# A change to a kernel

A Trainium2 kernel in Tile. Each change is traced through the code before it is run; then its result is given, and at the end why.

## The inputs

From the reference program:

~~~python
D_MODEL = 2048
BATCH = 1
SEQ = 256
DEPTH = 2
CHUNK = 64
N_META = 16
DN_ALPHA = (2 * DEPTH) ** 0.25
DN_BETA = (8 * DEPTH) ** -0.25
LN_EPS = 1e-5
RMS_EPS = 1e-6
S5_WIDTH = D_MODEL // 2
S5_GROUP = 16
S5_GROUPS = S5_WIDTH // S5_GROUP
S5_STATE = 64
MLA_HEADS = D_MODEL // 256
MLA_NOPE = 128
MLA_ROPE = 64
MLA_V = 128
MLA_Q_RANK = D_MODEL // 4
MLA_KV_RANK = D_MODEL // 8
ROPE_BASE = 10000.0
Q_BLOCK = 128
L0_IN = S5_WIDTH + MLA_Q_RANK + MLA_KV_RANK + MLA_ROPE
L0_MIX = S5_WIDTH + MLA_HEADS * MLA_V
SSD_INNER = 2 * D_MODEL
SSD_HEAD_DIM = 64
SSD_HEADS = SSD_INNER // SSD_HEAD_DIM
SSD_GROUPS = 8
SSD_HPG = SSD_HEADS // SSD_GROUPS
SSD_STATE = 128
SSD_CONV = 4
SSD_BLOCK = 128
SSD_CONV_DIM = SSD_INNER + 2 * SSD_GROUPS * SSD_STATE
L1_IN = SSD_INNER + SSD_CONV_DIM + SSD_HEADS
FFN_HIDDEN = -(-(8 * D_MODEL) // (3 * 256)) * 256
kernel_name = "hybrid_s5_mla_ssd_deepnorm_encoder"
_first_inputs = setup_inputs
_narrow_inputs = setup_inputs
~~~

The reference program's inputs, by name, type and shape:

~~~text
x: float32 [1, 256, 2048]
meta_tokens: float32 [16, 2048]
l0_w_in: float32 [2048, 1856]
l0_s5_log_dt: float32 [64]
l0_s5_a_re: float32 [64, 64]
l0_s5_a_im: float32 [64, 64]
l0_s5_b_re: float32 [64, 64, 16]
l0_s5_b_im: float32 [64, 64, 16]
l0_s5_c_re: float32 [64, 16, 64]
l0_s5_c_im: float32 [64, 16, 64]
l0_s5_d: float32 [1024]
l0_s5_w_glu: float32 [1024, 1024]
l0_mla_q_norm: float32 [512]
l0_mla_w_uq: float32 [512, 1536]
l0_mla_kv_norm: float32 [256]
l0_mla_w_ukv: float32 [256, 2048]
l0_w_out: float32 [2048, 2048]
l0_ln1_g: float32 [2048]
l0_ln1_b: float32 [2048]
l0_ffn_w_gate: float32 [2048, 5632]
l0_ffn_w_up: float32 [2048, 5632]
l0_ffn_w_down: float32 [5632, 2048]
l0_ln2_g: float32 [2048]
l0_ln2_b: float32 [2048]
l1_w_in: float32 [2048, 10304]
l1_conv_w: float32 [4, 6144]
l1_conv_b: float32 [6144]
l1_dt_bias: float32 [64]
l1_a_log: float32 [64]
l1_d: float32 [64]
l1_norm_g: float32 [4096]
l1_w_out: float32 [4096, 2048]
l1_ln1_g: float32 [2048]
l1_ln1_b: float32 [2048]
l1_ffn_w_gate: float32 [2048, 5632]
l1_ffn_w_up: float32 [2048, 5632]
l1_ffn_w_down: float32 [5632, 2048]
l1_ln2_g: float32 [2048]
l1_ln2_b: float32 [2048]
~~~

## The kernel

This version passes the check below. Parts that the changes do not touch are left out, as marked.

~~~python
import math
import numpy as np
import concourse.bass as bass
import concourse.tile as tile
from concourse import mybir
F32 = mybir.dt.float32
F32R = mybir.dt.float32r
I32 = mybir.dt.int32
AF = mybir.ActivationFunctionType
ALU = mybir.AluOpType
AX = mybir.AxisListType
PSUM = bass.MemoryType.PSUM
DRAM = bass.MemoryType.DRAM
P = 128
N = 272
NM = 16
NS = 256
D = 2048
DT = 16
KC = 8
ALPHA = 4.0 ** 0.25
LN_EPS = 1e-5
RMS_EPS = 1e-6
SCALE = 192.0 ** -0.5
NHT = 44
HH = 22
def seq_rows(ms, ks, first=0):
    s = [(m, k) for k in ks for m in ms[:first]]
    for m in ms[first:]:
        s += [(m, k) for k in ks]
    return s
KS = list(range(8, 16)) + list(range(8))
PRE = (3, 1, 1, 1, 1, 1, 2)
NPRE = sum(PRE)
def seq_pre(ms, ks):
    s, i = [], 0
    for n in PRE:
        s += [(m, k) for k in ks for m in ms[i:i + n]]
        i += n
    return s + seq_rows(ms[i:], ks)
SEQ = {
# ... lines 42 to 68 left out
VEC = {}
# ... lines 70 to 77 left out
NVEC = _c
class Trunk:
    def __init__(self, tc, A, out, dbg=None):
        self.tc, self.nc, self.A, self.out = tc, tc.nc, A, out
        self.dbg = dbg or {}
        self.uid = 0
    def dump(self, key, ap):
        if key in self.dbg:
            self.nc.sync.dma_start(self.dbg[key], ap)
    def weights(self, name):
        nc, src = self.nc, self.A["w_" + name]
        cache = {}
        def get(i):
            c = i // KC
            if c not in cache:
                cache.clear()
                st = self.wst.tile([P, KC * P], F32, tag="st", name=f"st_{name}_{c}")
# ... lines 95 to 98 left out
                hi = self.whl.tile([P, KC * P], F32R, tag="hi", name=f"hi_{name}_{c}")
                lo = self.whl.tile([P, KC * P], F32R, tag="lo", name=f"lo_{name}_{c}")
# ... lines 101 to 109 left out
    def linear(self, name, rhs, evac, n, pre=None, wide=False):
        nc = self.nc
        seq = SEQ[name]
        before = set(list(dict.fromkeys(m for m, _ in seq))[:NPRE]) if pre else set()
# ... lines 114 to 120 left out
        for i, (m, k) in enumerate(seq):
# ... lines 122 to 127 left out
            if m not in ps:
                ps[m] = self.turn[0].tile([P, 512], F32, tag="mm", name=f"mm_{name}_{m}")
# ... lines 130 to 140 left out
            if wide and nn == NS:
                nc.tensor.matmul(ps[m].rearrange("p (a b) -> p a b", a=2), lhsT=wh, rhs=x2, start=st, stop=False)
                nc.tensor.matmul(o, lhsT=wl, rhs=xh, start=False, stop=left[m] == 0)
            else:
                nc.tensor.matmul(o, lhsT=wh, rhs=xh, start=st, stop=False)
                nc.tensor.matmul(o, lhsT=wh, rhs=xl, start=False, stop=False)
                nc.tensor.matmul(o, lhsT=wl, rhs=xh, start=False, stop=left[m] == 0)
            if left[m] == 0:
                t = ps.pop(m)
# ... lines 150 to 152 left out
                if m not in before:
                    evac(m, o)
                    continue
                done.append((m, o))
                if len(done) < groups[0]:
                    continue
# ... lines 159 to 168 left out
    def merged(self, t, p, q):
        if q is None:
            return p
        self.nc.scalar.copy(t, q)
        self.nc.vector.tensor_tensor(t, t, p, op=ALU.add)
        return t
    def split(self, hi, lo, src):
        self.nc.scalar.copy(hi, src)
        self.nc.vector.tensor_tensor(lo, src, hi, op=ALU.subtract)
    @staticmethod
    def tok(n):
        return (68, 4) if n == N else (128, 2)
    def colsum(self, o, terms, ones, n):
        nc = self.nc
        tn, nt = self.tok(n)
        for i in range(nt):
            for j, t in enumerate(terms):
                last = nc.tensor.matmul(o[:, i:i + 1], lhsT=t[:, tn * i:tn * i + tn], rhs=ones[:, 0:1],
                                        start=j == 0, stop=j == len(terms) - 1)
        return last
    def spread(self, pool, ps, r, n):
        nc = self.nc
        tn, nt = self.tok(n)
        d = pool.tile([P, N], F32, tag="diag", bufs=1, name="diag")[:tn, :n]
        nc.vector.tensor_tensor(d.rearrange("p (a b) -> p a b", b=tn),
                                self.ident[:tn, :tn].unsqueeze(1).to_broadcast([tn, nt, tn]),
                                r.unsqueeze(2).to_broadcast([tn, nt, tn]), op=ALU.mult)
        o = ps.tile([P, 512], F32, tag="s", name="spread")[:, :n]
        nc.tensor.matmul(o, lhsT=self.ones[:tn, :], rhs=d, start=True, stop=True)
        return o
    def rsqrt(self, pool, v, n, act, e=None):
        nc = self.nc
        tn, nt = self.tok(n)
        r = pool.tile([P, 4], F32, tag="rs_r", bufs=2, name="rs_r")[:tn, :nt]
        t = pool.tile([P, 4], F32, tag="rs_t", bufs=2, name="rs_t")[:tn, :nt]
# ... lines 204 to 209 left out
        for _ in range(3 if e is not None else 0):
# ... lines 211 to 214 left out
        for _ in range(0 if e is not None else 1 if act else 3):
# ... lines 216 to 219 left out
    def rms(self, pool, ps, sq, w, n, e=None):
        nc = self.nc
        tn, nt = self.tok(n)
        c = ps.tile([P, 512], F32, tag="s", name="rms_c")[:tn, :nt]
        self.colsum(c, sq, self.ones, n)
        v = pool.tile([P, 4], F32, tag="rs_v", bufs=2, name="rs_v")[:tn, :nt]
        nc.vector.tensor_scalar(v, c, 1.0 / w, RMS_EPS, op0=ALU.mult, op1=ALU.add)
        return self.spread(pool, ps, self.rsqrt(pool, v, n, False, e), n)
    def vec(self, name, i):
        o, w = VEC[name]
        return self.vecs[:, o + i:o + i + 1]
    def ln_begin(self, pool, ps, xs, g=None, b=None, hx=None, late=0, tag=None):
        n = xs[0].shape[-1]
        if hx is not None:
            for j, v in ((N, g), (N + 1, b)):
                v = self.vecs[:, VEC[v][0]:VEC[v][0] + DT]
                self.split(hx[:, :, 0, j], hx[:, :, 1, j], v)
        return dict(pool=pool, ps=ps, xs=xs, n=n, g=g, b=b, hx=hx, late=late, tag=tag)
    def ln_pre(self, st, i):
        nc, x, g = self.nc, st["xs"][i], self.vec(st["g"], i)
        hi, lo = (st["hx"][:, i, c, N - st["n"]:N] for c in range(2))
        nc.scalar.activation(hi, x, AF.Identity, scale=g)
        nc.vector.scalar_tensor_tensor(lo, x, g, hi, op0=ALU.mult, op1=ALU.subtract)
    def ln_fix(self, st, t, p):
        nc, n = self.nc, st["n"]
        w = p.shape[-1] - 2
        c = self.res.tile([P, 2], F32, tag="ln_wc", bufs=4, name="ln_wc")
        nc.scalar.copy(c, p[:, w:w + 2])
        nc.vector.tensor_tensor(t[:, :w], p[:, :w], st["r"][:, n - w:n], op=ALU.mult)
        nc.vector.scalar_tensor_tensor(t[:, :w], st["nm"][:, n - w:n], c[:, 0:1], t[:, :w], op0=ALU.mult, op1=ALU.add)
        nc.scalar.activation(t[:, :w], t[:, :w], AF.Identity, bias=c[:, 1:2])
        return t[:, :w]
# ... lines 252 to 274 left out
    def ln_sums(self, st, i, x):
        nc, pool, n, xs = self.nc, st["pool"], st["n"], st["xs"]
        if i == 0:
            kp = st["ps"].tile([P, 512], F32, tag="s", name="ln_kp")[:, :n]
            nc.tensor.matmul(kp, lhsT=self.ones_first, rhs=x, start=True, stop=True)
            for key in ("k", "s1", "s2"):
                tag, bufs = st["tag"] or ("ln_" + key, 1)
                st[key] = pool.tile([P, N], F32, tag=tag, bufs=bufs, name="ln_" + key)[:, :n]
            if st["hx"] is None:
                st["m3"] = st["ps"].tile([P, 512], F32, tag="s", name="lo_m3")[0:3, :NS]
            nc.scalar.copy(st["k"], kp)
            nc.vector.tensor_tensor(x, x, st["k"], op=ALU.subtract)
            nc.scalar.activation(st["s2"], x, AF.Square)
            return
        q = pool.tile([P, N], F32, tag="ln_q", bufs=3, name="ln_q")[:, :n]
# ... lines 290 to 293 left out
        if i < DT - 2 or st["hx"] is not None:
            (nc.vector if i % 2 else nc.gpsimd).tensor_tensor(st["s1"], xs[0] if i == 1 else st["s1"], x, op=ALU.add)
            nc.gpsimd.tensor_tensor(st["s2"], st["s2"], q, op=ALU.add)
        tn, nt = self.tok(n)
        if st["hx"] is not None:
            if i == DT - 1:
                st["c"] = st["ps"].tile([P, 512], F32, tag="s", name="ln_c")[:tn, :16]
                st["mb"] = st["ps"].tile([P, 512], F32, tag="s", name="ln_mb")[:, :n]
                self.colsum(st["c"][:, 0:nt], [st["s1"]], self.ones_model, n)
                self.colsum(st["c"][:, 8:8 + nt], [st["s2"]], self.ones_model, n)
                nc.tensor.matmul(st["mb"], lhsT=self.ones_model, rhs=st["s1"], start=True, stop=True)
            return
        if i < DT - 2:
# ... lines 307 to 309 left out
        if i == DT - 2:
            st["c"] = st["ps"].tile([P, 512], F32, tag="s", name="ln_c")
        last = i == DT - 1
        o = 16 if last else 0
        c1, c2 = st["c"][:tn, o:o + nt], st["c"][:tn, o + 8:o + 8 + nt]
        a, b = ([x], [q]) if last else ([st["s1"], x], [st["s2"], q])
        self.colsum(c1, a, self.ones_model, n)
        self.colsum(c2, b, self.ones_model, n)
        for j, t in enumerate(a):
            nc.tensor.matmul(st["m3"], lhsT=self.ones_model[:, 0:3], rhs=t, start=not last and j == 0, stop=last)
        if last:
            st["b1"], st["b2"] = c1, c2
        else:
            st["a"] = pool.tile([P, 16], F32, name="ln_a")[:tn]
            nc.scalar.copy(st["a"][:, 0:nt], c1)
            nc.scalar.copy(st["a"][:, 8:8 + nt], c2)
            nc.scalar.activation(pool.tile([P, 1], F32, name="ln_pre"), st["a"][:, 8:9], AF.Sqrt)
    def ln_end(self, st):
        nc, pool, n = self.nc, st["pool"], st["n"]
        tn, nt = self.tok(n)
        sq = pool.tile([P, 4], F32, tag="rs_s", name="ln_sq")[:tn, :nt]
        v = pool.tile([P, 4], F32, tag="rs_v", bufs=2, name="ln_v")[:tn, :nt]
        if st["hx"] is None:
            mu = pool.tile([P, 4], F32, tag="rs_m", name="ln_mu")[:tn, :nt]
            nc.vector.tensor_tensor(mu, st["b1"], st["a"][:, 0:nt], op=ALU.add)
            nc.vector.tensor_tensor(sq, mu, mu, op=ALU.mult)
            nc.vector.tensor_tensor(sq, st["a"][:, 8:8 + nt], sq, op=ALU.subtract)
            nc.vector.scalar_tensor_tensor(v, st["b2"], LN_EPS, sq, op0=ALU.add, op1=ALU.add)
            st["r"] = self.rsqrt(pool, v, n, True)
            return
        nc.scalar.activation(sq, st["c"][:, 0:nt], AF.Square)
        nc.vector.scalar_tensor_tensor(v, st["c"][:, 8:8 + nt], LN_EPS, sq, op0=ALU.add, op1=ALU.subtract)
        r = self.rsqrt(pool, v, n, False)
        rb = self.spread(pool, st["ps"], r, n)
        st["r"] = self.res.tile([P, N], F32, tag="ln_r", name="ln_r")[:, :n]
        st["nm"] = self.res.tile([P, N], F32, tag="ln_nm", name="ln_nm")[:, :n]
        nc.scalar.copy(st["r"], rb)
        nc.vector.scalar_tensor_tensor(st["nm"], st["mb"], -1.0, st["r"], op0=ALU.mult, op1=ALU.mult)
    def ln_apply(self, st, i):
        nc, n, x = self.nc, st["n"], st["xs"][i]
        nc.vector.tensor_tensor(x, x, st["r"], op=ALU.mult)
        nc.vector.tensor_tensor(x, x, st["nm"], op=ALU.add)
        nc.scalar.activation(x, x, AF.Identity, bias=self.vec(st["b"], i), scale=self.vec(st["g"], i))
    def out_begin(self, pool):
        nc = self.nc
        b = pool.tile([P, D], F32, name="lo_b")
        nc.sync.dma_start(b, self.A["ln_last"][1].partition_broadcast(P))
        sel = pool.tile([3, 4], F32, name="lo_sel")
        for j, c in ((0, 1), (2, 2)):
            nc.vector.tensor_scalar(sel[:, j:j + 1], self.ident[0:3, c:c + 1], -1.0 if c == 1 else 1.0, None,
                                    op0=ALU.mult)
            nc.vector.tensor_scalar(sel[:, j + 1:j + 2], self.ident[0:3, c:c + 1], 2.0 if c == 1 else -2.0,
                                    -1.0 if c == 1 else 1.0, op0=ALU.mult, op1=ALU.add)
        g3 = pool.tile([3, D], F32R, name="lo_g")
        for q in range(4):
            f = slice(512 * q, 512 * q + 512)
            w = pool.tile([3, 512], F32, tag="lo_w", bufs=1, name="lo_w")
            wh = pool.tile([3, 512], F32R, tag="lo_wh", bufs=1, name="lo_wh")
            nc.sync.dma_start(w, self.A["ln_last"][0, f].partition_broadcast(3))
            self.parts(g3[:, f], w, wh, sel[:, 2:4])
        return dict(b=b, sel=sel, g=g3, tp=[])
    def parts(self, o, w, wh, sel):
        self.nc.scalar.activation(wh, w, AF.Identity, scale=sel[:, 1:2])
        self.nc.vector.scalar_tensor_tensor(o, w, sel[:, 0:1], wh, op0=ALU.mult, op1=ALU.add)
    def out_scale(self, st, i):
        x, e = st["xs"][i], st["ends"]
        if i == DT - 1:
            e["last"] = st["pool"].tile([P, NS], F32, name="lo_x")
            self.nc.scalar.activation(e["last"], x, AF.Identity, scale=self.vec(st["g"], i))
            return
        self.nc.scalar.activation(x, x, AF.Identity, scale=self.vec(st["g"], i))
    def out_tp(self, st, i, late=False):
        nc, e = self.nc, st["ends"]
        for j in range(8):
            q, h = j // 2, j % 2
            if j == len(e["tp"]):
                if 4 * q + 1 > i or (j > 1 and not late) or (j > 4 and i < DT - 1) or (j > 5 and i < DT):
                    return
                if 1 < j < 6:
                    tp = self.turn[0].tile([P, 512], F32, tag="mm", name="ln_tp")
                    self.turn = self.turn[1:] + self.turn[:1]
                else:
                    tp = st["ps"].tile([P, 512], F32, tag="s", name="ln_tp")
                e["tp"].append([tp, 0])
            t = e["tp"][j]
            while t[1] < 4 and 4 * q + t[1] <= i:
                k = 4 * q + t[1]
                x = e["last"] if k == DT - 1 else st["xs"][k]
                nc.tensor.matmul(t[0][:, 128 * t[1]:128 * t[1] + 128], lhsT=x[:, 128 * h:128 * h + 128],
                                 rhs=self.ident, is_transpose=True, start=t[1] == 0, stop=False)
                t[1] += 1
    def ln_out(self, st):
        nc, pool, e = self.nc, st["pool"], st["ends"]
        mu = pool.tile([3, NS], F32R, name="lo_mu")
        muh = pool.tile([3, NS], F32R, name="lo_muh")
        self.parts(mu, st["m3"], muh, e["sel"][:, 0:2])
        for j in range(8):
            q, h = j // 2, j % 2
# ... lines 408 to 410 left out
            tp = e["tp"][j][0]
            nc.tensor.matmul(tp, lhsT=mu[:, 128 * h:128 * h + 128], rhs=e["g"][:, f], start=False, stop=True)
            o = pool.tile([P, 512], F32, tag="ln_o", bufs=8, name="ln_o")
            r = st["r"][:, h:h + 1]
# ... lines 415 to 417 left out
            else:
                nc.vector.scalar_tensor_tensor(o, tp, r, e["b"][:, f], op0=ALU.mult, op1=ALU.add)
            nc.sync.dma_start(self.out[128 * h:128 * h + 128, f], o)
    def ln_split(self, st):
        for i in KS:
            self.split(st["hx"][:, i, 0, N - st["n"]:N], st["hx"][:, i, 1, N - st["n"]:N], st["xs"][i])
    def run(self):
        tc, nc, A = self.tc, self.nc, self.A
        with tc.tile_pool(name="const", bufs=1) as cp, \
                tc.tile_pool(name="res", bufs=1) as res, \
                tc.tile_pool(name="wst", bufs=4) as self.wst, \
                tc.tile_pool(name="whl", bufs=3) as self.whl, \
                tc.tile_pool(name="mm", bufs=3, space=PSUM) as self.mm, \
                tc.tile_pool(name="scr", bufs=1, space=DRAM) as self.scr:
            self.res = res
            self.vecs = cp.tile([P, NVEC], F32, name="vecs")
            self.ident = cp.tile([P, P], F32, name="ident")
            self.ones_model = cp.tile([P, P], F32, name="ones_model")
            nc.gpsimd.memset(self.ones_model, 1.0 / D)
            self.ones_first = cp.tile([P, P], F32, name="ones_first")
            nc.gpsimd.memset(self.ones_first, 1.0 / P)
            self.ones = cp.tile([P, P], F32, name="ones")
            nc.gpsimd.memset(self.ones, 1.0)
            self.halfpi = cp.tile([P, 1], F32, name="halfpi")
# ... lines 442 to 446 left out
    def operand(self, name):
        return self.res.tile([P, DT, 2, N + 2], F32R, tag="hx", name=name)
    def ffn(self, x, st, layer, n, g, b):
# ... lines 450 to 452 left out
        with tc.tile_pool(name=f"ffn{layer}", bufs=1) as pool, \
                tc.tile_pool(name=f"ffnmx{layer}", bufs=1, space=PSUM) as mx, \
                tc.tile_pool(name=f"ffnps{layer}", bufs=4, space=PSUM) as ps:
# ... lines 456 to 459 left out
            def rhs(k, m, e=0):
                return hx[:, k, :, o:N + e]
            def fix():
                return pool.tile([P, N], F32, tag="fix", bufs=4, name="fix")
            for half in range(2):
                ax = pool.tile([P, HH, 2, n], F32R, tag="ax", name=f"ax{layer}{half}")
                hold = {}
                def evac(m, p, q=None):
                    s = pool.tile([P, n], F32, tag="silu", bufs=5, name="silu")
                    if m < NHT:
                        hold[m] = s
                        behind[0] = nc.scalar.activation(s, self.merged(s, p, q), AF.Silu).ins
                        return
                    j = m - NHT
                    p = self.merged(s, p, q)
                    s = hold.pop(j)
                    behind[1] = nc.vector.tensor_tensor(s, s, p, op=ALU.mult).ins
                    self.split(ax[:, j - half * HH, 0, :], ax[:, j - half * HH, 1, :], s)
                pre = (st, fix) if half == 0 else None
                self.linear(("gu_a", "gu_b")[half] + str(layer), rhs, evac, n, pre, True)
# ... lines 480 to 489 left out
                def rhs_d(k, m):
                    return ax[:, k - half * HH, :, :]
                def evac_d(m, p, q=None):
                    if half == 0:
                        nc.vector.scalar_tensor_tensor(xs[m], xs[m], ALPHA, p, op0=ALU.mult, op1=ALU.add)
                        if q is not None:
                            nc.vector.tensor_tensor(xs[m], xs[m], q, op=ALU.add)
                    else:
                        self.ln_add(st2, m, p, q)
# ... lines 499 to 503 left out
    def layer0_mixer(self, hx):
        tc, nc, A = self.tc, self.nc, self.A
        with tc.tile_pool(name="l0", bufs=1) as pool, \
                tc.tile_pool(name="l0pa", bufs=3, space=PSUM) as pa, \
                tc.tile_pool(name="l0ps", bufs=2, space=PSUM) as ps:
            self.turn = (self.mm,)
            s5_pool = tc.tile_pool(name="s5", bufs=1)
            s5 = s5_pool.__enter__()
            def work(name):
                return pool.tile([P, N], F32, tag="w", bufs=10, name=name)
            loaded = {}
            def rhs(k, m):
                c = k // 2
                if c not in loaded:
                    if c % 4 == 0:
                        loaded["t"] = pool.tile([P, 8, N], F32, tag=f"t{c // 4 + 1}", name="xin")
                    t = loaded[c] = loaded["t"][:, 2 * (c % 4):2 * (c % 4) + 2, :]
                    for j in range(0, 2, 2 if c else 1):
                        e, f = slice(j, 2 if c else j + 1), slice(2 * c + j, 2 * c + 2 if c else j + 1)
                        (nc.sync if c else nc.scalar).dma_start(t[:, e], A["xT"][:, f, :])
                        self.split(hx[:, f, 0, :N], hx[:, f, 1, :N], t[:, e])
                return hx[:, k, :, :N]
            cos = pool.tile([P, N], F32, name="cos")
            sin = pool.tile([P, N], F32, name="sin")
            perm = pool.tile([P, P], F32, name="perm")
            ql = pool.tile([P, 4, N], F32, tag="qr", name="ql")
            kvl = pool.tile([P, 2, N], F32, name="kvl")
            kr = pool.tile([P, N], F32, name="kr")
            u = pool.tile([P, 8, N], F32, name="u")
            sq = {}
            def rope(dst, src):
                xs = work("rope_x")
                nc.scalar.copy(xs, src)
                sw = pa.tile([P, 512], F32, tag="s", name="rope_sw")[:, :N]
                nc.tensor.matmul(sw, lhsT=perm, rhs=xs, start=True, stop=True)
                t = work("rope_t")
                nc.vector.tensor_tensor(t, sw, sin, op=ALU.mult)
                nc.vector.tensor_tensor(xs, xs, cos, op=ALU.mult)
                nc.vector.tensor_tensor(dst, xs, t, op=ALU.add)
            def rms(lat, nt, g, hi, lo):
                tot = work("sq")
                nc.scalar.activation(tot, lat[:, 0, :], AF.Square)
                for i in range(1, nt):
                    q = work("sq")
                    nc.scalar.activation(q, lat[:, i, :], AF.Square)
                    nc.vector.tensor_tensor(tot, tot, q, op=ALU.add)
                r = self.rms(pool, pa, [tot], nt * P, N)
                for i in range(nt):
                    nc.vector.scalar_tensor_tensor(lat[:, i, :], lat[:, i, :], self.vec(g, i), r,
                                                   op0=ALU.mult, op1=ALU.mult)
                    self.split(hi[:, i, :], lo[:, i, :], lat[:, i, :])
            qn = pool.tile([P, 2, 4, N], F32R, tag="t2", name="qn")
            kn = pool.tile([P, 2, 2, N], F32R, name="kn")
            def evac_a(m, p):
                if m < 12:
                    nc.scalar.copy(ql[:, m - 8, :], p)
                    if m == 11:
                        rms(ql, 4, "qg", qn[:, 0], qn[:, 1])
                elif m < 14:
                    nc.scalar.copy(kvl[:, m - 12, :], p)
                    if m == 13:
                        rms(kvl, 2, "kvg", kn[:, 0], kn[:, 1])
                else:
                    rope(kr, p)
            S = S5(self, s5, ps, u)
            def evac_u(m, p):
                nc.scalar.copy(u[:, m, :], p)
                S.run(m)
            def evac_0(m, p):
                if m < 8:
                    nc.scalar.copy(u[:, m, :], p)
                else:
                    evac_a(m, p)
            self.linear("in0b", rhs, evac_0, N)
            S.load()
            for t, a in ((self.ident, "ident"), (self.vecs, "vecs"), (cos, "cos"), (sin, "sin"), (perm, "perm")):
                nc.sync.dma_start(t, A[a])
            S.setup()
            self.linear("in0a", rhs, evac_0, N)
            qk = self.res.tile([P, DT, N], F32, tag="x", name="qk")
            qr = pool.tile([P, 4, N], F32, tag="qr", name="qrope")
            def evac_q(m, p):
                if m < 8:
                    nc.scalar.copy(qk[:, m, :], p)
                else:
                    rope(qr[:, m - 8, :], p)
            self.linear("uq", lambda k, m: qn[:, :, k, :], evac_q, N)
            def evac_k(m, p):
                nc.scalar.copy(qk[:, 8 + m, :], p)
            S.run(0)
            self.linear("ukv", lambda k, m: kn[:, :, k, :], evac_k, N)
            v = pool.tile([P, 3, 1024], F32, tag="t1", name="v")
            wv = []
            for k in range(2):
                w = self.wst.tile([P, KC * P], F32, tag="st", name=f"wv{k}")
                nc.sync.dma_start(w[:, :1024], A["w_v"][k])
                wv.append(w)
            for i, (t0, tn) in enumerate(self.KT):
                for c in range(2):
                    vp = self.mm.tile([P, 512], F32, tag="mm", name="vp")
                    for k in range(2):
                        nc.tensor.matmul(vp[:tn, :], lhsT=kvl[:, k, t0:t0 + tn],
                                         rhs=wv[k][:, 512 * c:512 * c + 512], start=k == 0, stop=k == 1)
                    nc.scalar.copy(v[:tn, i, 512 * c:512 * c + 512], vp[:tn, :])
            self.dump("qk", qk)
            self.dump("qr", qr)
            self.dump("kr", kr)
            self.dump("v", v)
            S.run(1)
            probs = self.scores(pool, work, pa, 0, qk, qr, kr)
            for h in range(8):
                nxt = self.scores(pool, work, pa, h + 1, qk, qr, kr) if h < 7 else None
                last = self.values(work, pa, h, probs, v, qk[:, h, :])
                probs = nxt
                if h < 6:
                    self.linear(f"in0_{h + 2}", rhs, evac_u, N)
            s5_pool.__exit__(None, None, None)
            mx = self.operand("mix")
            for h in range(8):
                self.split(mx[:, 8 + h, 0, :N], mx[:, 8 + h, 1, :N], qk[:, h, :])
            x = self.res.tile([P, DT, N], F32, tag="x", name="x0")
            for c in range(4):
                nc.sync.dma_start(x[:, 4 * c:4 * c + 4, :], A["xT"][:, 4 * c:4 * c + 4, :])
            def mix(k, m):
                return mx[:, k, :, :N]
            def evac_b(m, p):
                nc.vector.scalar_tensor_tensor(x[:, m, :], x[:, m, :], ALPHA, p, op0=ALU.mult, op1=ALU.add)
            self.linear("out0b", mix, evac_b, N)
            gh = pool.tile([P, 4, 2, N], F32R, tag="t1", name="gh")
            gl = pool.tile([P, 4, 2, N], F32R, tag="t2", name="gl")
            gx = [(gh, gl)[i // 4][:, i % 4] for i in range(8)]
            with tc.issue_after(last.ins):
                for i in range(8):
                    nc.scalar.activation(u[:, i, :], u[:, i, :], AF.Gelu_apprx_tanh)
            for i in range(8):
                self.split(gx[i][:, 0, :], gx[i][:, 1, :], u[:, i, :])
            self.dump("g", u)
            def evac_g(m, p):
                s = work("sg")
                nc.scalar.activation(s, p, AF.Sigmoid)
                nc.vector.tensor_tensor(s, s, u[:, m, :], op=ALU.mult)
                self.split(mx[:, m, 0, :N], mx[:, m, 1, :N], s)
            self.linear("glu", lambda k, m: gx[k], evac_g, N)
            ln_pool = tc.tile_pool(name="l0ln", bufs=1)
            st = self.ln_begin(ln_pool.__enter__(), ps, [x[:, i, :] for i in range(DT)],
                               "ln00g", "ln00b", mx, 8)
            def evac_o(m, p):
                self.ln_add(st, m, p)
            self.linear("out0a", mix, evac_o, N)
            self.ln_end(st)
            ln_pool.__exit__(None, None, None)
        return x, st
    QT = ((0, 80, 80), (80, 128, 208), (208, 64, 272))
    KT = ((0, 80), (80, 128), (208, 64))
    def scores(self, pool, work, ps, h, qk, qr, kr):
        nc = self.nc
        ba = ps.tile([P, 512], F32, tag="s", name="sc_a")
        bb = ps.tile([P, 512], F32, tag="s", name="sc_b")
        where = (ba[:, 0:80], ba[:, 80:288], bb[:, 0:272])
        hp = 64 * (h % 2)
        probs = []
        for i, (q0, nq, nk) in enumerate(self.QT):
            s = where[i][:nq, :]
            nc.tensor.matmul(s, lhsT=qk[:, h, q0:q0 + nq], rhs=qk[:, 8 + h, :nk], start=True, stop=False)
            nc.tensor.matmul(s, lhsT=qr[hp:hp + 64, h // 2, q0:q0 + nq], rhs=kr[hp:hp + 64, :nk],
                             start=False, stop=True)
        for i, (q0, nq, nk) in enumerate(self.QT):
            s = where[i][:nq, :]
            if i == 0:
                nc.vector.memset(s[0:16, 16:80], -1e30)
            if i == 1:
                nc.vector.memset(s[0:64, 144:208], -1e30)
            m = pool.tile([P, 1], F32, tag=f"mx{i}", bufs=2, name="mx")[:nq, :]
            z = pool.tile([P, 1], F32, tag=f"sm{i}", bufs=2, name="sm")[:nq, :]
            p = work("prob")[:nq, :nk]
            nc.vector.tensor_reduce(m, s, axis=AX.X, op=ALU.max)
            nc.vector.tensor_scalar(m, m, -SCALE, None, op0=ALU.mult)
            nc.scalar.activation(p, s, AF.Exp, bias=m, scale=SCALE, accum_out=z)
            nc.vector.reciprocal(z, z)
            nc.vector.tensor_scalar(p, p, z, None, op0=ALU.mult)
            probs.append(p)
        return probs
    def values(self, work, ps, h, probs, v, out):
        nc = self.nc
        ta = ps.tile([P, 512], F32, tag="s", name="pt_a")
        ot = self.mm.tile([P, 512], F32, tag="mm", name="att_o")
        o = ot[:, :N]
        dst = (ta[:, 0:272], ta[:, 272:464], ot[:, 288:352])
        for i, (q0, nq, nk) in enumerate(self.QT):
            for j, (k0, kn) in enumerate(self.KT):
                if k0 < nk:
                    nc.tensor.transpose(dst[j][:kn, q0 - k0:q0 - k0 + nq], probs[i][:, k0:k0 + kn],
                                        self.ident[:nq, :nq])
        pts = []
        for j, (k0, kn) in enumerate(self.KT):
            t = work("pt")[:kn, :N - k0]
            nc.scalar.copy(t, dst[j][:kn, :])
            pts.append(t)
        for j, (k0, kn) in enumerate(self.KT):
            nc.tensor.matmul(o[:, k0:N], lhsT=v[:kn, j, 128 * h:128 * h + 128], rhs=pts[j],
                             start=j == 0, stop=j == 2)
        return nc.scalar.copy(out, o)
    def layer1_mixer(self, x, st0):
        tc, nc, A = self.tc, self.nc, self.A
        with tc.tile_pool(name="l1", bufs=1) as pool, \
                tc.tile_pool(name="l1mx", bufs=1, space=PSUM) as mx, \
                tc.tile_pool(name="l1ps", bufs=4, space=PSUM) as ps:
            self.turn = (self.mm, self.mm, mx, self.mm)
            mask = pool.tile([P, 416], F32, name="ssd_mask")
            nc.scalar.dma_start(mask, A["ssd_mask"])
            bt = pool.tile([P, 8, N], F32, name="bt")
            ct = pool.tile([P, 8, NS], F32, name="ct")
            cst = pool.tile([P, 3, 64], F32, name="cst")
            dtt = pool.tile([P, 3, 64], F32, name="dtt")
            csd = self.scr.tile([64, N], F32, name="cs_dram")
            ST = ((0, 128), (128, 128), (256, 16))
            hx = st0["hx"]
            def rhs(k, m, e=0):
                o = N - ncols(m)
                return hx[:, k, :, o:N + e]
            def ncols(m):
                return NS if m < 32 else 260 if 72 <= m < 80 else N
            def conv(m, p, dst, n):
                t = pool.tile([P, N], F32, tag="conv", bufs=3, name="conv")[:, :n]
                i = m - 32
                wo, bo = VEC["cw"][0] + 4 * i, VEC["cb"][0] + i
                w = [self.vecs[:, wo + c:wo + c + 1] for c in range(4)]
                nc.scalar.activation(t, p, AF.Identity, bias=self.vecs[:, bo:bo + 1], scale=w[3])
                for c in (1, 2, 3):
                    nc.vector.scalar_tensor_tensor(t[:, c:], p[:, :n - c], w[3 - c], t[:, c:],
                                                   op0=ALU.mult, op1=ALU.add)
                nd = dst.shape[-1]
                nc.scalar.activation(dst, t[:, n - nd:], AF.Silu)
            def evac_h(m, p):
                if m < 72:
                    conv(m, p, bt[:, m - 64, :], N)
                elif m < 80:
                    conv(m, p, ct[:, m - 72, :], 260)
                else:
                    self.steps(pool, ps, p, cst, dtt, csd, ST)
            def fix():
                return pool.tile([P, N], F32, tag="xs", bufs=8, name="fix")
# ... lines 746 to 752 left out
            def proj(g):
                def evac(m, p, q=None):
                    if m < 32:
                        z = pool.tile([P, NS], F32, tag="z", bufs=8, name="z")
                        nc.scalar.activation(z, self.merged(z, p, q), AF.Silu)
                        z_t[m] = z
                    else:
                        xs = pool.tile([P, N], F32, tag="xs", bufs=8, name="xs")
                        conv(m, p, xs, N)
                        xs_t[m - 32] = xs
                self.linear(f"in1_{g}", rhs, evac, ncols, wide=True)
            def wout(name, ks, first, final):
                def evac(m, p):
                    if first:
                        nc.vector.scalar_tensor_tensor(xl[m], xl[m], ALPHA, p, op0=ALU.mult, op1=ALU.add)
                    elif final:
                        self.ln_add(st, m, p)
                    else:
                        nc.vector.tensor_tensor(xl[m], xl[m], p, op=ALU.add)
                def yr(k, m):
                    return ys[k // 4][:, k % 4]
                self.linear(name, yr, evac, NS)
# ... lines 775 to 791 left out
    def steps(self, pool, ps, p, cst, dtt, csd, ST):
        nc = self.nc
        def tl(tag):
            return pool.tile([P, N], F32, tag="xs", bufs=8, name=tag)
# ... lines 796 to 807 left out
        dt = e
        nc.vector.scalar_tensor_tensor(dt, x, 0.0, y, op0=ALU.max, op1=ALU.add)
        a = pool.tile([P, 1], F32, name="dt_a")
        nc.scalar.activation(a, self.vec("alog", 0), AF.Exp)
# ... lines 812 to 815 left out
        nc.vector.tensor_tensor_scan(cs, one, x, 0.0, ALU.mult, ALU.add)
        nc.sync.dma_start(csd, cs[0:64, :])
        for src, dst in ((cs, cst), (dt, dtt)):
            t = ps.tile([P, 512], F32, tag="s", name="dt_t")
            for i, (s0, sn) in enumerate(ST):
                nc.tensor.transpose(t[:sn, 64 * i:64 * i + 64], src[0:64, s0:s0 + sn], self.ident[0:64, 0:64])
            nc.scalar.copy(dst[:, 0:2, :], t[:, 0:128])
            nc.scalar.copy(dst[0:16, 2, :], t[0:16, 128:192])
    def ssd(self, pool, ps, g, bt, ct, cst, dtt, csd, mask, xs_t, z_t, ST):
        nc = self.nc
        LT = ((0, 0, 256), (256, 112, 144), (400, 240, 16))
        csb = pool.tile([P, 8, NS], F32, tag="csb", name="csb")
        nc.sync.dma_start(csb, csd[8 * g:8 * g + 8, NM:N].partition_broadcast(P))
        cp = ps.tile([P, 512], F32, tag="s", name="cb_p")
        for i, (s0, sn) in enumerate(ST):
            c, l0, ln = LT[i]
            nc.tensor.matmul(cp[:sn, c:c + ln], lhsT=bt[:, g, s0:s0 + sn], rhs=ct[:, g, l0:l0 + ln],
                             start=True, stop=True)
        cb = pool.tile([P, 416], F32, tag="cb", name="cb")
        nc.vector.tensor_tensor(cb[:, 0:400], cp[:, 0:400], mask[:, 0:400], op=ALU.mult)
        nc.vector.tensor_tensor(cb[0:16, 400:416], cp[0:16, 400:416], mask[0:16, 400:416], op=ALU.mult)
        de = pool.tile([P, 8, 416], F32, tag="de", name="de")
        for r in range(8):
            h = 8 * g + r
            for i, (s0, sn) in enumerate(ST):
                c, l0, ln = LT[i]
                nc.vector.tensor_scalar(de[:sn, r, c:c + ln], csb[:sn, r, l0:l0 + ln], cst[:sn, i, h:h + 1], 0.0,
                                        op0=ALU.subtract, op1=ALU.min)
        for half in range(2):
            rs = slice(4 * half, 4 * half + 4)
# ... lines 846 to 851 left out
        xd = pool.tile([P, 3, 512], F32, tag="xd", name="xd")
        for i, (s0, sn) in enumerate(ST):
            t = ps.tile([P, 512], F32, tag="s", name="xs_p")
            for j in range(4):
                nc.tensor.transpose(t[:sn, 128 * j:128 * j + 128], xs_t[4 * g + j][:, s0:s0 + sn], self.ident)
            nc.vector.tensor_tensor(xd[:sn, i, :].rearrange("p (h d) -> p h d", d=64),
                                    t[:sn, :].rearrange("p (h d) -> p h d", d=64),
                                    dtt[:sn, i, 8 * g:8 * g + 8].unsqueeze(2).to_broadcast([sn, 8, 64]), op=ALU.mult)
        yf, tot = [], None
        for j in range(4):
            yp = ps.tile([P, 512], F32, tag="s", name="y_p")
            for i, (s0, sn) in enumerate(ST):
                c, l0, ln = LT[i]
                for e in range(2):
                    nc.tensor.matmul(yp[64 * e:64 * e + 64, l0:l0 + ln],
                                     lhsT=xd[:sn, i, 128 * j + 64 * e:128 * j + 64 * e + 64],
                                     rhs=de[:sn, 2 * j + e, c:c + ln], start=i == 0, stop=i == 2)
            y = pool.tile([P, NS], F32, tag="y", bufs=2, name="y")
# ... lines 870 to 874 left out
            if j:
                q = pool.tile([P, N], F32, tag="ln_q", bufs=3, name="yq")[:, :NS]
                nc.scalar.activation(q, y, AF.Square)
                nc.vector.tensor_tensor(tot, tot, q, op=ALU.add)
            else:
                tot = pool.tile([P, NS], F32, tag="yt", bufs=2, name="yt")
                nc.scalar.activation(tot, y, AF.Square)
            yf.append(y)
        return yf, tot
    def ssd_norm(self, pool, ps, g, f, ys):
        nc = self.nc
        yf, tot = f
        yx = ys[g] = pool.tile([P, 4, 2, NS], F32R, tag="yx", bufs=4, name="yx")
        r = self.rms(pool, ps, [tot], 512, NS, nc.gpsimd)
        for j in range(4):
            nc.vector.scalar_tensor_tensor(yf[j], yf[j], self.vec("ssd_g", 4 * g + j), r, op0=ALU.mult, op1=ALU.mult)
            self.split(yx[:, j, 0, :], yx[:, j, 1, :], yf[j])
class S5:
    def __init__(self, T, pool, ps, u):
        self.T, self.pool, self.ps, self.u = T, pool, ps, u
        self.nc = T.nc
    def t(self, name, shape, dt=F32, bufs=None, tag=None):
        return self.pool.tile([P] + shape, dt, name=name, tag=tag or name, bufs=bufs)
# ... lines 898 to 930 left out
    def zsqr(self, o, a):
        v = self.nc.vector
        t = self.t("zs", [64], tag="cm2", bufs=1).rearrange("p (r a) -> p r a", r=2)
        v.tensor_tensor(t, a, a, op=ALU.mult)
        v.scalar_tensor_tensor(o[:, 1], a[:, 0], 2.0, a[:, 1], op0=ALU.mult, op1=ALU.mult)
        v.tensor_tensor(o[:, 0], t[:, 0], t[:, 1], op=ALU.subtract)
    def expm1(self, x, name):
# ... lines 938 to 941 left out
        v.tensor_scalar(ok, x, -87.0, None, op0=ALU.is_ge)
        v.tensor_scalar(xc, x, -87.0, 88.0, op0=ALU.max, op1=ALU.min)
        v.tensor_scalar(k, xc, 1.4426950408889634, 12582912.0, op0=ALU.mult, op1=ALU.add)
        v.tensor_scalar(k, k, -12582912.0, None, op0=ALU.add)
# ... lines 946 to 957 left out
    def load(self):
        self.prm = self.t("prm", [3, 32], tag="ro0")
        self.nc.sync.dma_start(self.prm, self.T.A["s5p"])
    def setup(self):
        nc, T = self.nc, self.T
# ... lines 963 to 965 left out
        dt, _ = self.expm1(ldt, "dt")
# ... lines 967 to 976 left out
        v.scalar_tensor_tensor(r, k, -3.0199159819e-7, r, op0=ALU.mult, op1=ALU.add)
        v.tensor_scalar(r, r, -3.1415925, 3.1415925, op0=ALU.max, op1=ALU.min)
        z1 = self.t("z1", [2, 32])
        cs, sn = z1[:, 0], z1[:, 1]
# ... lines 981 to 1026 left out
        for j in range(1, 7):
            self.zsqr(wz[:, :, j], wz[:, :, j - 1])
        for (tz, lo, n) in ((ez, 0, 8), (gz, 3, 9)):
            nc.gpsimd.memset(tz[:, 0, :, 0], 1.0)
            nc.gpsimd.memset(tz[:, 1, :, 0], 0.0)
            w, j = 1, lo
            while w < n:
                m = min(w, n - w)
                self.zmul(tz[:, :, :, w:w + m], tz[:, :, :, 0:m], wz[:, :, j], [32, m])
                w, j = 2 * w, j + 1
# ... lines 1037 to 1039 left out
        with self.T.tc.issue_after(behind):
            nc.gpsimd.memset(gb, 0.0)
            for b in range(2):
# ... lines 1043 to 1045 left out
                for z in (ca, kb, m4):
                    nc.gpsimd.memset(z, 0.0)
                self.zb.append((gb, ca, kb, m4))
        self.ready = {}
        self.prep(0)
    def prep(self, q):
        nc, T = self.nc, self.T
        g = nc.gpsimd
        gb, ca, _, _ = self.zb[q % 2]
        s = slice(4 * q, 4 * q + 4)
        bc = self.t("bc", [4, 4, 16], bufs=1)
        nc.sync.dma_start(bc, T.A["s5bc"][:, s])
        cr, ci, nci = self.t("cr", [4, 16]), self.t("ci", [4, 16]), self.t("nci", [4, 16])
        fr = self.fr[:, s].unsqueeze(2).to_broadcast([P, 4, 16])
        fi = self.fi[:, s].unsqueeze(2).to_broadcast([P, 4, 16])
        self.cmul(g, cr, ci, bc[:, :, 2, :], bc[:, :, 3, :], fr, fi, [4, 16])
        nc.scalar.mul(nci, ci, -1.0)
        for (o, n, k0, xr, xi, sign) in ((gb, 4, 1, bc[:, :, 0, :], bc[:, :, 1, :], 1), (ca, 5, 0, cr, ci, -1)):
            ar = self.pr[:, s, k0:k0 + n].unsqueeze(3).to_broadcast([P, 4, n, 16])
            ai = self.pi[:, s, k0:k0 + n].unsqueeze(3).to_broadcast([P, 4, n, 16])
            xn = (nci if sign < 0 else xi).unsqueeze(2).to_broadcast([P, 4, n, 16])
            xr = xr.unsqueeze(2).to_broadcast([P, 4, n, 16])
# ... lines 1068 to 1076 left out
            for h in range(2):
                hs = slice(64 * h, 64 * h + 64)
                nc.scalar.copy(o[hs, 0, :, :, h, :], t1[hs])
                nc.scalar.copy(o[hs, 1, :, :, h, :], t3[hs])
    def prep_pe(self, q):
        nc, T = self.nc, self.T
# ... lines 1083 to 1086 left out
        for ri in range(2):
            tp = self.ps.tile([P, 512], F32, tag="s", name="gt_p")
            for t in range(4):
                nc.tensor.transpose(tp[:, 128 * t:128 * t + 128],
                                    gb[:, ri, t].rearrange("p a b c -> p (a b c)"), T.ident)
            nc.scalar.copy(gt[:, ri].rearrange("p a b -> p (a b)"), tp)
        kp = self.ps.tile([P, 512], F32, tag="s", name="kb_p")[:, :128]
        for t in range(4):
            for ri in range(2):
                nc.tensor.matmul(kp[32 * t:32 * t + 32, :], lhsT=gb[:, ri, t, 3].rearrange("p a b -> p (a b)"),
                                 rhs=ca[:, ri, t, 1:5].rearrange("p a b c -> p (a b c)"),
                                 start=ri == 0, stop=ri == 1)
        for t in range(4):
            b = slice(32 * t, 32 * t + 32)
            nc.scalar.copy(kb[b, :, b], kp[b, :].rearrange("p (a b) -> p a b", b=32))
        ec, es = self.t("ec", [4, 72], bufs=1), self.t("es", [4, 72], bufs=1)
        sh = [P, 4, 9, 8]
# ... lines 1104 to 1111 left out
    def run(self, q):
# ... lines 1113 to 1119 left out
        ud = T.scr.tile([4, 32, N], F32, name=f"u_dram{q}")
        nc.sync.dma_start(ud.rearrange("t r n -> (t r) n"), u[:, q, :])
        u2 = self.t("u2", [4, N], bufs=1)
        for k in range(4):
            nc.sync.dma_start(u2[32 * k:32 * k + 32, :, 0:N - k], ud[:, :, k:N].rearrange("t r n -> r t n"))
        w = []
        for ri in range(2):
            wp = self.ps.tile([P, 512], F32, tag="s", name="w_p")[:, :272].rearrange("p (a b) -> p a b", b=68)
            for t in range(4):
                nc.tensor.matmul(wp[:, t, :], lhsT=gt[:, ri, t, :],
                                 rhs=u2[:, t, :].rearrange("p (c k) -> p c k", k=4)[:, :, 0],
                                 start=True, stop=True)
            w.append(wp)
        c, s = ec[:, :, 0:68], es[:, :, 0:68]
        a1, a2, b1, b2 = (self.t(f"ro{i}", [4, 68]) for i in range(4))
# ... lines 1135 to 1141 left out
        def fl(t):
            return t.rearrange("p a b -> p (a b)")
# ... lines 1144 to 1152 left out
        yp = self.ps.tile([P, 512], F32, tag="s", name="s5y_p")[:, :N]
        yv = yp.rearrange("p (c k) -> p c k", k=4)
        uv = u[:, q, :].rearrange("p (c k) -> p c k", k=4)
        for d in range(4):
            nc.tensor.matmul(yv[:, :, d:4], lhsT=kb[:, 3 - d, :], rhs=uv[:, :, 0:4 - d], start=d == 0, stop=False)
        for k in range(4):
            for ri in range(2):
                for t in range(4):
                    nc.tensor.matmul(yv[32 * t:32 * t + 32, 1:68, k],
                                     lhsT=ca[:, ri, t, 3 - k].rearrange("p a b -> p (a b)"),
                                     rhs=(sr, si)[ri][:, t, 0:67], start=False, stop=k == 3 and ri == 1)
# ... lines 1164 to 1168 left out
def _tiles(w, seq):
    k, m = w.shape
    t = w.reshape(k // P, P, m // P, P).transpose(0, 2, 1, 3)
    ms = np.array([s[0] for s in seq])
    ks = np.array([s[1] for s in seq])
    t = t[ks, ms].reshape(len(seq) // KC, KC, P, P).transpose(0, 2, 1, 3)
    return np.ascontiguousarray(t).reshape(len(seq) // KC, P, KC * P)
def _cols(v):
    return v.reshape(-1, P).T
def arrays(inputs):
    I = {k: np.asarray(v) for k, v in inputs.items()}
    f32 = np.float32
    A = {}
# ... lines 1182 to 1220 left out
    def st(a):
        return a.reshape((32, 2, 64) + a.shape[2:]).transpose((1, 2, 0) + tuple(range(3, a.ndim + 1))).reshape(
            (P, 32) + a.shape[2:])
# ... lines 1224 to 1244 left out
def kernel(**inputs):
    import concourse.bacc as bacc
    from concourse.bass_utils import run_bass_kernel_spmd
    A = arrays(inputs)
    nc = bacc.Bacc("TRN2", target_bir_lowering=False, num_devices=1)
    feed, aps = {}, {}
    for name, a in A.items():
        feed["in_" + name] = a
        aps[name] = nc.dram_tensor("in_" + name, a.shape, mybir.dt.from_np(a.dtype), kind="ExternalInput").ap()
    out = nc.dram_tensor("out_0", (NS, D), F32, kind="ExternalOutput").ap()
# ... lines 1255 to 1260 left out
~~~

## The check

Each version is built for the chip and then run in the instruction-level simulator with its race detector on. The run must end, and the outputs must be finite and agree with the reference within bounds. A version can fail by a data race, a semaphore race, a deadlock, NaN or inf, wrong values, a read of memory that it has not written, or a refusal by the build. The simulator fills memory that was never written with NaN and refuses most reads of bytes that still belong to an earlier tile. Tile gives a tile its slot at its first write; tiles of one tag take their slots in the order in which the code first writes them, while other ready work may be reordered; a deadlock over slots is found when the kernel is built.

## Change 1, to the kernel above

~~~diff
--- before.py
+++ after.py
@@ -596,14 +596,17 @@
             wv = []
             for k in range(2):
                 w = self.wst.tile([P, KC * P], F32, tag="st", name=f"wv{k}")
-                nc.sync.dma_start(w[:, :1024], A["w_v"][k])
-                wv.append(w)
+                nc.sync.dma_start(w, A["w_v"][k])
+                wv.append([self.whl.tile([P, KC * P], F32R, tag=t, name=f"{t}_wv{k}") for t in ("hi", "lo")])
+                self.split(*wv[-1], w)
             for i, (t0, tn) in enumerate(self.KT):
                 for c in range(2):
                     vp = self.mm.tile([P, 512], F32, tag="mm", name="vp")
-                    for k in range(2):
-                        nc.tensor.matmul(vp[:tn, :], lhsT=kvl[:, k, t0:t0 + tn],
-                                         rhs=wv[k][:, 512 * c:512 * c + 512], start=k == 0, stop=k == 1)
+                    terms = [(a, b, k) for k in range(2) for a, b in ((0, 0), (1, 0), (0, 1))]
+                    for a, b, k in terms:
+                        nc.tensor.matmul(vp[:tn, :], lhsT=kn[:, a, k, t0:t0 + tn],
+                                         rhs=wv[k][b][:, 512 * c:512 * c + 512],
+                                         start=(a, b, k) == terms[0], stop=(a, b, k) == terms[-1])
                     nc.scalar.copy(v[:tn, i, 512 * c:512 * c + 512], vp[:tn, :])
             self.dump("qk", qk)
             self.dump("qr", qr)
@@ -653,13 +656,13 @@
             self.ln_end(st)
             ln_pool.__exit__(None, None, None)
         return x, st
-    QT = ((0, 80, 80), (80, 128, 208), (208, 64, 272))
+    QT = ((0, 16, 16), (16, 128, 144), (144, 128, 272))
     KT = ((0, 80), (80, 128), (208, 64))
     def scores(self, pool, work, ps, h, qk, qr, kr):
         nc = self.nc
         ba = ps.tile([P, 512], F32, tag="s", name="sc_a")
         bb = ps.tile([P, 512], F32, tag="s", name="sc_b")
-        where = (ba[:, 0:80], ba[:, 80:288], bb[:, 0:272])
+        where = (ba[:, 0:16], ba[:, 16:160], bb[:, 0:272])
         hp = 64 * (h % 2)
         probs = []
         for i, (q0, nq, nk) in enumerate(self.QT):
@@ -669,10 +672,8 @@
                              start=False, stop=True)
         for i, (q0, nq, nk) in enumerate(self.QT):
             s = where[i][:nq, :]
-            if i == 0:
-                nc.vector.memset(s[0:16, 16:80], -1e30)
-            if i == 1:
-                nc.vector.memset(s[0:64, 144:208], -1e30)
+            if i:
+                nc.vector.memset(s[0:64, nk - 64:nk], -1e30)
             m = pool.tile([P, 1], F32, tag=f"mx{i}", bufs=2, name="mx")[:nq, :]
             z = pool.tile([P, 1], F32, tag=f"sm{i}", bufs=2, name="sm")[:nq, :]
             p = work("prob")[:nq, :nk]
@@ -692,15 +693,17 @@
         for i, (q0, nq, nk) in enumerate(self.QT):
             for j, (k0, kn) in enumerate(self.KT):
                 if k0 < nk:
-                    nc.tensor.transpose(dst[j][:kn, q0 - k0:q0 - k0 + nq], probs[i][:, k0:k0 + kn],
-                                        self.ident[:nq, :nq])
-        pts = []
-        for j, (k0, kn) in enumerate(self.KT):
-            t = work("pt")[:kn, :N - k0]
-            nc.scalar.copy(t, dst[j][:kn, :])
-            pts.append(t)
-        for j, (k0, kn) in enumerate(self.KT):
-            nc.tensor.matmul(o[:, k0:N], lhsT=v[:kn, j, 128 * h:128 * h + 128], rhs=pts[j],
+                    a, kn = max(k0 - q0, 0), min(kn, nk - k0)
+                    nc.tensor.transpose(dst[j][:kn, q0 + a - k0:q0 + nq - k0], probs[i][a:nq, k0:k0 + kn],
+                                        self.ident[a:nq, a:nq])
+        parts = ((0, 0, 80, 0), (1, 0, 64, 80), (1, 64, 128, 144), (2, 0, 64, 208))
+        pts = [work("pt")[:, :N - k0] for k0, _ in self.KT]
+        for j, a, b, q0 in parts:
+            k0 = self.KT[j][0]
+            nc.scalar.copy(pts[j][a:b, q0 - k0:N - k0], dst[j][a:b, q0 - k0:])
+        for j, b, q0, q1 in ((0, 80, 0, N), (1, 64, 80, 144), (1, 128, 144, N), (2, 64, 208, N)):
+            k0 = self.KT[j][0]
+            nc.tensor.matmul(o[:, q0:q1], lhsT=v[:b, j, 128 * h:128 * h + 128], rhs=pts[j][:b, q0 - k0:q1 - k0],
                              start=j == 0, stop=j == 2)
         return nc.scalar.copy(out, o)
     def layer1_mixer(self, x, st0):
~~~

### Trace

1. The diff, hunk by hunk.
 - `wv`: the DMA fills all of `w` (1024 columns, as before). Each weight is split into F32R tiles of `self.whl`, tags `hi` and `lo`. The V matmuls use `kn` and those tiles, six terms per `vp`.
 - `QT` becomes (0,16,16), (16,128,144), (144,128,272). `where` becomes `ba[:,0:16]`, `ba[:,16:160]`, `bb[:,0:272]`.
 - Masks: for i = 1, 2 a memset of `s[0:64, nk-64:nk]`; none for i = 0.
 - `values`: transposes take `probs[i][a:nq, k0:k0+kn]` with a clipped `kn`. Copies follow `parts`. The value product is cut into four matmuls. Banks: `ta` (tag `s` of `l0pa`, 3 slots) and `ot` (tag `mm`).

2. The `wv` hunk: are all bytes written first? `KC * P` is 1024, so `w` is filled whole by `A["w_v"][k]`, the same source that used to fill `w[:, :1024]`. `self.split(hi, lo, w)` writes both halves before any matmul. `kn` is filled by `rms(kvl, 2, "kvg", kn[:, 0], kn[:, 1])`, whose split follows the normalisation of `kvl`; so `kn[:, a, k]` holds hi/lo parts of what `kvl[:, k]` held.

3. Terms: for k = 0 these are hi·hi, lo·hi, hi·lo; then the same for k = 1. `start` is true at (0,0,0) only and `stop` at (0,1,1) only. One bank of 512 fp32 columns, rows :80, :128, :64. The dropped lo·lo term is the one `linear` drops also. Values agree with the fp32 product up to a small rounding.

4. Slots for the two `hi` and two `lo` tiles: `whl` has 3 per tag, and two are held until the last `vp`. The next `hi` writer in code order is a later `linear` (`in0_2`), after the V loop has released them. The body of `get` is partly left out, but nothing in the V loop calls it, so no cycle over slots arises here. `wst` tiles are freed after their split, with 4 slots for 2.

5. Scores. Which keys may each query see? With 16 meta rows and 64-row chunks the limits are 16, 80, 144, 208, 272. The old code agrees: tile 0 masked rows 0:16 over keys 16:80. New tile 1 holds queries 16–143 with keys 0–143; its rows 0:64 are queries 16–79, masked over 80:144. New tile 2 holds 144–271; rows 0:64 are queries 144–207, masked over 208:272. Tile 0 needs no mask, since it computes only 16 keys. This closes correctly by those numbers.

6. Banks of the scores: `ba` columns 0:16 and 16:160 are disjoint, widths 16 and 144 as `nk`. The i = 0 group is issued to its stop before the i = 1 `start` clears bits of the bank, so the clearing costs nothing; the Trainium skill's PSUM page says only bits, not data, are cleared.

7. Transposes, by hand.
 - i=0, j=0: a=0, kn=min(80,16)=16: `dst[0][:16, 0:16]`. j=1, 2: 80 and 208 are not below 16, skipped.
 - i=1, j=0: kn=80, `dst[0][:80, 16:144]`. j=1: a=64, kn=min(128,64)=64, `dst[1][:64, 0:64]` from `probs[1][64:128, 80:144]`. j=2: 208 < 144 is false.
 - i=2, j=0: `dst[0][:80, 144:272]`. j=1: a=0, kn=128, `dst[1][:128, 64:192]`. j=2: a=64, kn=64, `dst[2][:64, 0:64]`.
 Shapes match, and `self.ident[64:128, 64:128]` is an identity starting on the partition where the probabilities start.

8. Do the row tiles collide in bank `ta`? The Trainium skill's PSUM page warns of TensorE writes from different row tiles into one bank. In issue order the row spans for `ta` are 0–15, 0–127, 64–127, 0–127, 0–127. Each neighbour overlaps its predecessor in array rows, and the one pair in disjoint row groups, 0–15 and 64–127, differs in tiling mode (32 against 64 rows). The row-64 transpose for `dst[2]` lands in `ot`, another bank. No collision is established.

9. What is left unwritten? In `dst[0]`, rows 16–79 of columns 0–15 are written by nobody: i=0 writes only 16 output rows there, and the others start at column 16. In `dst[1]`, rows 64–127 of columns 0–63 are unwritten too. Does any copy read either?

10. `dst[1]`: parts (1,0,64,80) reads rows 0:64, columns 0:192, written by i=1 and i=2. Part (1,64,128,144) reads rows 64:128 from column 144−80 = 64, written by i=2. The hole is skipped. The matmuls match: (1,64,80,144) reads `pts[1][:64, 0:64]`, and (1,128,144,N) reads `pts[1][:128, 64:192]`. `dst[2]` is fully written in rows :64.

11. `dst[0]`: part (0,0,80,0) runs `nc.scalar.copy(pts[0][0:80, 0:272], dst[0][0:80, 0:])`. This covers rows 16–79 × columns 0–15, the hole of step 9. Does some line zero it? `ta` is only created by `ps.tile(...)` and then written by the transposes; no memset is in `values`. In the old code the i=0 transpose, with nq=80 and kn=80, filled that block, with masked probabilities of zero; the shrink to 16 keys removes that writer.

12. What are those bytes? `ta` takes one of 3 `l0pa` slots, already used by `rope_sw`, the rms tiles and the two score tiles of head 0 and head 1 before `values` of head 0. They belong to an earlier tile of the slot, or were never written. An fp32 transpose writes only its output partitions; marking bits for a quadrant does not write data to partitions 16–31, and rows 32–79 are in other quadrants altogether. The read is therefore refused on every schedule.

13. Were it allowed, the matmul (0,80,0,N) would multiply `v[:80]` by that block for queries 0–15, corrupting meta-token outputs; that is a later effect of the same fault.

14. Remaining places: `work` tiles per head are still 3 `prob` and 3 `pt`, at most 9 live from 10 slots with a head ahead, first written in the order 0, 1, 2. The scalar copies start at partitions 0 or 64. The product starts with the j=0 matmul over 0:272, and the later three accumulate on written columns.

15. Weighing: the V split, masks, slots and row tiles hold. The copy of `dst[0][0:80, 0:]` in head 0 reads 64 rows × 16 columns of PSUM that this tile never wrote, independent of ordering. The forecast is that the run stops at that read.

Verdict before the run: it reads memory that it has not written, or goes out of bounds (chance of passing: 4 in 100).

### Result

The version read memory that it had not written, or went out of bounds.

~~~text
RuntimeError: Attempt to read data for psum tensor pt_a_1890 (id: 64) accessed memory that's potentially conflicting with
  - sc_b_1823 (line 664, 
~~~

## Trying a fix

Steps 9, 11 and 12 found it: `pt_a_1890` is `ta`, and part `(0, 0, 80, 0)` reads its hole, whose bytes still belong to `sc_b_1823`, made at line 664 (`bb`). The message is cut there. Copy and product must both skip that hole.

~~~diff
--- before.py
+++ after.py
@@ -697,13 +697,13 @@
                     nc.tensor.transpose(dst[j][:kn, q0 + a - k0:q0 + nq - k0], probs[i][a:nq, k0:k0 + kn],
                                         self.ident[a:nq, a:nq])
-        parts = ((0, 0, 80, 0), (1, 0, 64, 80), (1, 64, 128, 144), (2, 0, 64, 208))
+        parts = ((0, 0, 16, 0, 16), (0, 0, 80, 16, N), (1, 0, 64, 80, N), (1, 64, 128, 144, N), (2, 0, 64, 208, N))
         pts = [work("pt")[:, :N - k0] for k0, _ in self.KT]
-        for j, a, b, q0 in parts:
+        for j, a, b, q0, q1 in parts:
             k0 = self.KT[j][0]
-            nc.scalar.copy(pts[j][a:b, q0 - k0:N - k0], dst[j][a:b, q0 - k0:])
-        for j, b, q0, q1 in ((0, 80, 0, N), (1, 64, 80, 144), (1, 128, 144, N), (2, 64, 208, N)):
+            nc.scalar.copy(pts[j][a:b, q0 - k0:q1 - k0], dst[j][a:b, q0 - k0:q1 - k0])
+        for j, b, q0, q1 in ((0, 16, 0, 16), (0, 80, 16, N), (1, 64, 80, 144), (1, 128, 144, N), (2, 64, 208, N)):
             k0 = self.KT[j][0]
             nc.tensor.matmul(o[:, q0:q1], lhsT=v[:b, j, 128 * h:128 * h + 128], rhs=pts[j][:b, q0 - k0:q1 - k0],
-                             start=j == 0, stop=j == 2)
+                             start=j == 0, stop=q0 == 0 or j == 2)
         return nc.scalar.copy(out, o)
     def layer1_mixer(self, x, st0):
~~~

Queries 0 to 15 now copy and multiply only rows 0:16; later queries read rows 0:80, all transposed. The other parts keep their rectangles. The new risk is a second `start` among the product matmuls in the bank of `o`: it clears bits, but columns 0:16 are already complete and receive no further sum. Slot counts stay the same. A fault hidden behind the refused read, such as one in a later head, remains possible but looks unlikely. Chance of passing: 88 in 100.

The patched version passed the check.

The run confirms that, with the hole left out of copy and product, the version passes; it was not run on a chip. The patch cures the fault: queries 0–15 meet only the 16 keys whose probabilities were transposed, and the narrowed `QT` stays. It costs one more `nc.scalar.copy` and one more matmul per head. The second `start` ran only as part of the whole patch.

## Why change 1 failed

The rule comes from the checker: most reads of bytes that still belong to an earlier tile are refused, a copy's among them, so every byte of a copied rectangle needs a writer in the present tile. Before the change, the `QT` entry `(0, 80, 80)` gave that writer, and the masked scores had become zeros through Exp.

On a chip (not run) the stale raw scores would enter the j = 0 product for queries 0–15. The code settles that this is harm: nothing overwrites the block before the copy.

The trace in hindsight. The forecast was right, and by the real cause. Step 9 found the hole, and steps 11 and 12 decided it; all three hold. The result settles step 12's alternative: the bytes belonged to an earlier tile rather than never having been written. The pass of the patched version bears this out, since it leaves the V split, the masks and the banks of the scores as change 1 made them. Step 4 touches `get`, whose body is partly left out, but it closes on the printed V loop, which does not call it. What steps 6 and 8 say of banks and row tiles is not tested on a chip by either run.

To carry over. When a change narrows what is written into a tile, such as the key range of an attention tile, and a rectangle of that tile is later read, check that every element of the rectangle still has a writer, since masked entries that were written as zeros may have been what filled it.
